# A change to a kernel

A Trainium2 kernel in raw Bass. Each change is traced through the code before it is run; then its result is given, and at the end why.

## The inputs

From the reference program:

~~~python
D_MODEL = 1024
BATCH = 1
SEQ = 256
DEPTH = 2
N_MIXERS = 2
N_SSM_LAYERS = (DEPTH + 1) // 2
N_ATTN_LAYERS = DEPTH // 2
SSM_WIDTH = D_MODEL
SSM_GROUP = 16
SSM_GROUPS = SSM_WIDTH // SSM_GROUP
SSM_STATE = 64
DT_MIN = 1e-3
DT_MAX = 1e-1
HEAD_DIM = 128
N_HEADS = D_MODEL // HEAD_DIM
ATTN_WIDTH = N_HEADS * HEAD_DIM
ROT_DIM = HEAD_DIM // 4
ROPE_THETA = 500000.0
MOBA_BLOCK = 256
MOBA_TOPK = 3
Q_CHUNK = 128
NORM_EPS = 1e-6
MLA_HEADS = 8
MLA_NOPE = 64
MLA_ROPE = 32
MLA_V = 64
MLA_Q_RANK = 256
MLA_KV_RANK = 128
Q_BLOCK = 128
CONV_CH = 512
CONV_WIDTH = 31
RET_HEADS = 4
RET_DK = 128
RET_DV = 256
RET_CHUNK = 128
FFN_HIDDEN = -(-8 * D_MODEL // (3 * 256)) * 256
N_BRANCH = 3
ROPE_BASE = 10000.0
EPS = 1e-6
IN_SPLITS = (MLA_Q_RANK, MLA_KV_RANK, MLA_ROPE, 2 * CONV_CH,
             RET_HEADS * RET_DK, RET_HEADS * RET_DK, RET_HEADS * RET_DV, RET_HEADS * RET_DV,
             N_BRANCH * D_MODEL)
_drawn_inputs = setup_inputs
def setup_inputs(seed=0):
    out = dict(first_inputs(seed))
    for name, value in second_inputs(seed + 1).items():
        if name != "x":
            out[name + "_2"] = value
    return out
def setup_inputs(seed=0):
    import zlib
    import numpy as np
    out = dict(_drawn_inputs(seed))
    spreads = {}
    factors = {'norm_g': 3.538,
     'ssm_a_re': 43.493,
     'ssm_b_glu': 8.0,
     'attn_q_gain': 8.0,
     'attn_k_gain': 8.0,
     'ln_ffn_post_2': 16.783,
     'mla_q_norm_2': 21.819,
     'mla_kv_norm_2': 8.0,
     'conv_ln_g_2': 22.512,
     'conv_ln_b_2': 23.856,
     'ret_gn_g_2': 27.552,
     'ln_mix_post_2': 8.0,
     'ln_ffn_pre_2': 3.658,
     'conv_b_dw_2': 8.0,
     'ret_decay_logits_2': 29.72}
    for name, (base, spread) in spreads.items():
        noise = np.random.default_rng([zlib.crc32(name.encode()), seed]).standard_normal(out[name].shape)
        drawn = base * np.exp(spread * noise) if base else spread * noise
        out[name] = __import__('jax').numpy.asarray(drawn.astype(out[name].dtype))
    for name, factor in factors.items():
        out[name] = (out[name] * factor).astype(out[name].dtype)
    return out
~~~

## The kernel

This version passes the check below. Parts that the changes do not touch are left out, as marked.

~~~python
import math
from contextlib import ExitStack
import numpy as np
import concourse.bass as bass
from concourse import mybir
F32 = mybir.dt.float32
F32R = mybir.dt.float32r
I32 = mybir.dt.int32
ALU = mybir.AluOpType
ACT = mybir.ActivationFunctionType
AX = mybir.AxisListType.X
P = 128
SEQ = 256
TT = SEQ // P
# ... lines 15 to 20 left out
Q = GROUPS // 2
PARTS = 4
PQ = Q // PARTS
PCOLS = D // PARTS
# ... lines 25 to 28 left out
DEPTH2 = 2
MLA_H, NOPE, ROPE, MV = 8, 64, 32, 64
MQK = NOPE + ROPE
QR, KVR = 256, 128
# ... lines 33 to 43 left out
WHOLE = 16
# ... lines 45 to 48 left out
def weight_plan():
    chunks = []
    def add(name, n, width, ktiles):
        slots = [(k, min(2, ktiles - k)) for k in range(0, ktiles, 2)]
        for i in range(n):
            chunks.append((f"{name}{i}", width, slots))
    add("ssm_in.", 4, 512, DT)
    add("glu.", 2, 512, DT)
    add("ssm_out.", 2, 512, DT)
    for i in ATTN_ORDER:
        chunks.append((f"attn_in.{i}", 512, [(k, 2) for k in range(0, DT, 2)]))
    add("attn_out.", 2, 512, DT)
# ... lines 61 to 70 stand in the diff
        add(f"L{l}.ret_o.", 2, 512, DT)
        add(f"L{l}.conv_o.", 2, 512, 4)
        add(f"L{l}.out.", 2, 512, DT)
        add(f"L{l}.ffn.", HID // FCH, 2 * FCH, DT)
        add(f"L{l}.down.", 2, 512, HT)
    slot, off, table, slots = 0, 0, {}, []
    for c, (name, width, parts) in enumerate(chunks):
        table[name] = dict(index=c, width=width, first=slot, n=len(parts))
        for k, nk in parts:
# ... lines 80 to 84 left out
    half = dim // 2
# ... lines 86 to 89 left out
CAUSAL = P + SEQ
# ... lines 91 to 99 left out
def shape_constants():
# ... lines 101 to 112 left out
    base = np.float32(10000.0)
# ... lines 114 to 128 left out
def build(nc, stream, consts, x_in, ssm_ab, ssm_ldt, ssm_bc, rows, qk_gain, positions, decay, conv_p, lat_gain, out):
    table, slots, _ = weight_plan()
    NS = len(slots)
# ... lines 132 to 139 left out
    tiled = ["glu.0", "glu.1", "ssm_out.1", "attn_out.0", "attn_out.1"] + [f"L{l}.{n}.1" for l in range(DEPTH2) for n in ("conv_o", "out", "down")]
# ... lines 141 to 143 left out
    ctx = ExitStack()
    with ctx:
        def sb(name, shape, dt=F32, scope=None):
            return (scope or ctx).enter_context(nc.sbuf_tensor(name, shape, dt))
# ... lines 148 to 154 stand in the diff
            bcq = sb("ssm_by_pair", [P, 4, Q, GROUP], F32, s0)
        with ExitStack() as s0:
            raw = sb("weights_raw", [P, R, SLOT], F32, s0)
        w_lo = sb("weights_lo", [P, R, SLOT], F32R)
        with ExitStack() as s0:
            c_alt = sb("c_mats_alt", [P, 4, PQ, SUB * GROUP], F32, s0)
# ... lines 161 to 167 stand in the diff
            p = n % R0 if n < WHOLE else min(range(R + R_MORE * more), key=lambda p: last_in.get(p, -1))
            place.append(p)
            if n >= WHOLE:
                last_in[p] = n
        loads = [place[:n + 1].count(place[n]) for n in range(NS)]
        before = [max((m for m in range(n) if place[m] == place[n]), default=None) for n in range(NS)]
        for a in begins:
            for p in range(R, R + R_MORE):
                n = min(n for n in range(a + R, NS) if place[n] == p)
                before[n] = max(a, before[n] or 0)
        def high(n, cols):
            return w_hi[:, place[n], cols] if place[n] < R else hi_more[:, place[n] - R, cols]
        def whole(n, cols):
# ... lines 181 to 186 stand in the diff
        hT = sb("h_T", [P, TT, D])
        gains = sb("gains", [P, 2, D])
        junk = sb("junk", [P, D])
# ... lines 190 to 202 left out
        with ExitStack() as s1:
# ... lines 204 to 207 left out
            par = sb("ssm_par", [P, 20, Q], F32, s1)
# ... lines 209 to 256 left out
        with ExitStack() as s4:
# ... lines 258 to 262 left out
            c_hi, c_lo = mo_hi, mo_lo
# ... lines 264 to 271 left out
            gates = sb("gates_T", [P, 3, TT, D], F32, s4)
            with ExitStack() as s5:
                cT = sb("lat_T", [P, TT, QR + KVR + ROPE], F32, s5)
# ... lines 275 to 286 stand in the diff
                m_st = sb("m_stat", [P, 2, 8], F32, s5)
            with ExitStack() as s6:
                r_qk = sb("r_qk_F", [P, RH, 512], F32, s6)
                r_s = sb("r_scores_T", [P, 2, TT, SEQ], F32, s6)
            with ExitStack() as s6:
                sb("conv_rows_offset", [P, 56], F32, s6)
# ... lines 293 to 302 left out
        acc = [[ctx.enter_context(nc.psum_tensor(f"acc{p}{t}", [P, 512], F32)) for t in range(TT)] for p in range(2)]
        turned_bank = [ctx.enter_context(nc.psum_tensor(f"turned{i}", [P, 512], F32)) for i in range(2)]
        mixed_bank = [ctx.enter_context(nc.psum_tensor(f"mixed{i}", [P, 512], F32)) for i in range(2)]
        consts_in, ssm_in = sem("consts_in"), sem("ssm_in")
# ... lines 307 to 322 left out
        hi_made = sem("weights_hi_made")
        lo_made = sem("weights_lo_made")
# ... lines 325 to 399 left out
        mla_copied = sem("mla_copied")
# ... lines 401 to 453 left out
        def split_name(name):
            layer = int(name[1]) if name[0] == "L" else 0
            kind = name.split(".", 1)[1] if name[0] == "L" else name
            base = kind.rstrip("0123456789")
            return layer, base, int(kind[len(base):])
        def reader_of(name, t):
            l, kind, i = split_name(name)
            n = 2 * i + t + 1
            return {
                "ssm_in.": (u_copied, n) if i < 2 else (z_silu, n - 4),
                "glu.": ((glu_biased, 2 * t + i + 1) if name[0] != "L" else
                         (conv_a_copied, 2 * l + t + 1) if i == 0 else (conv_tanh_made, 2 * l + t + 1)),
# ... lines 466 to 473 stand in the diff
                "mla_o.": (mla_weighed, 4 * l + n), "conv_o.": (conv_weighed, 4 * l + n),
                "ret_o.": (ret_weighed, 4 * l + n),
                "out.": (mix_scaled, 4 * l + n), "down.": (ffn_scaled, 4 * l + n),
                "ffn.": (ffn0_hid, TT * l + t + 1) if i == 0 else (ffn_gated if t == 0 else ffn_hid, FFN_F * l + i),
            }[kind]
# ... lines 479 to 518 left out
        def _(pe):
            pos = 0
            acc_user = [None, None]
            mix_user = [None, None]
            def whole_slot(s, par, first, last, tiles=range(TT)):
                pe.wait_ge(raw_in[place[pos]], landed(pos))
                w = s["width"]
                for t in tiles:
                    if first and acc_user[par]:
                        who, value = reader_of(acc_user[par], t)
                        pe.wait_ge(who, value)
                    for kk in range(s["nk"]):
                        k = s["k"] + kk
                        i = pe.matmul(acc[par][t][:, 0:w], f0[:, k, t * P:(t + 1) * P], whole(pos, slice(kk * w, (kk + 1) * w)),
                                      start=first and kk == 0, stop=last and kk == s["nk"] - 1)
                return i
            def wait_turned(n):
                if n > DT // 2:
                    pe.wait_ge(turned_lo, n - DT // 2)
# ... lines 538 to 547 stand in the diff
                    return h2_hi, h2_lo, 0
                if ".conv_o." in chunk:
                    return cf_hi, cf_lo, 0
# ... lines 551 to 564 stand in the diff
                        o = acc[par][m // 2][:, (m % 2) * SEQ:(m % 2 + 1) * SEQ]
# ... lines 566 to 571 stand in the diff
                c = table[s["chunk"]]
                par, w = c["par"], s["width"]
                hi, lo, k0 = f_tiles(s["chunk"])
                first, last = at == c["start"], at == c["end"] - 1
                if t == 0:
                    pe.wait_ge(lo_made, at + 1 - WHOLE)
                if first and acc_user[par]:
                    who, value = reader_of(acc_user[par], t)
                    pe.wait_ge(who, value)
                for kk in range(s["nk"]):
                    k = k0 + s["k"] + kk
                    wh, wl = (f(at, slice(kk * w, (kk + 1) * w)) for f in (high, low))
                    xh, xl = (f[:, k, t * P:(t + 1) * P] for f in (hi, lo))
# ... lines 585 to 589 left out
            def run(n):
                nonlocal pos
                for _ in range(n):
                    s = slots[pos]
                    c = table[s["chunk"]]
                    par = c["par"]
                    first, last = pos == c["start"], pos == c["end"] - 1
                    if pos < WHOLE:
# ... lines 598 to 605 stand in the diff
                    i.then_inc(slot_used, 1)
                    acc_user[par] = s["chunk"]
                    pos += 1
# ... lines 609 to 644 left out
            def turn(name, ktiles, src, ready, feeds=False, behind=1, begin=0):
# ... lines 646 to 653 left out
                for k in range(begin, ktiles, 2):
# ... lines 655 to 658 left out
                    for t in range(TT):
                        who, value = ready(t, k)
                        pe.wait_ge(who, value)
# ... lines 662 to 833 left out
            def heads(tag, n_heads, dk, src_q, src_k, qk, probs, probs_t, base, masked, roped, gap, product, ahead=()):
                for i in range(n_heads + 1):
# ... lines 836 to 852 left out
                    if i < n_heads:
                        pe.wait_ge(qk_copied, done + 1)
                        b = mix(f"{tag}.s{i}", *((scores_masked, done + 1) if masked else (probs_made, 2 * done + 2)))
                        for qt in range(TT):
                            cols = (slice(0, P), slice(P, CAUSAL))[qt] if masked else slice(qt * SEQ, (qt + 1) * SEQ)
# ... lines 858 to 868 left out
            def attn_gap():
                if slots[pos]["chunk"].startswith("attn_out."):
                    pe.wait_ge(attn_lo, slots[pos]["k"] // 2 + 1)
# ... lines 872 to 883 left out
            for l in range(DEPTH2):
# ... lines 885 to 895 left out
                def turned_rope():
                    pe.wait_ge(mla_roped, 2 * TT * (l + 1))
                    b = mix(f"L{l}.mla.qr", qk_copied, HEADS + 2 * l + 1)
                    for n in range(2):
                        for t in range(TT):
                            x = pe.transpose(b[:, n * SEQ + t * P:n * SEQ + (t + 1) * P],
                                             mq[:, t, 4 * n:4 * n + 4, :].rearrange("p h d -> p (h d)"), ident)
                    x.then_inc(mixed, 1)
                    b = mix(f"L{l}.mla.kr", qk_copied, HEADS + 2 * l + 2)
                    for t in range(TT):
# ... lines 906 to 912 stand in the diff
                    for qt in range(TT):
                        for e in range(2):
                            rows_ = slice(NOPE * e, NOPE * (e + 1))
                            pe.matmul(b[e][:, qt * SEQ:(qt + 1) * SEQ], qn[rows_, pair, qt * P:(qt + 1) * P], kn[rows_, pair, :],
# ... lines 917 to 924 left out
                def turned_probs(pair):
                    pe.wait_ge(probs_scaled, 2 * (HEADS + MLA_H * l + 2 * pair + 2))
                    wait_turned(len(turn_at))
                    for e in range(2):
                        probs_at[f"L{l}.{2 * pair + e}"] = pos
                        for qt in range(TT):
                            for kt in range(TT):
                                n = 2 * kt + qt
# ... lines 933 to 939 stand in the diff
                    wait_turned(n - 1)
                    for kt in range(TT):
                        for e in range(2):
                            x = pe.matmul(turned_bank[n % 2][MV * e:MV * (e + 1), 0:SEQ], mv[:, kt, 2 * pair + e, :],
# ... lines 944 to 1053 left out
        def _(sp):
# ... lines 1055 to 1068 left out
            def y_to_rows(qd):
# ... lines 1070 to 1072 left out
                cols = slice(qd * PCOLS, (qd + 1) * PCOLS)
# ... lines 1074 to 1079 left out
            for s, d in enumerate(slots):
                n = d["nk"] * d["width"]
                if s < DT // 2:
                    cols = slice(s * 2 * P, (s + 1) * 2 * P)
                    sp.dma_start(xT[:, :, cols], x_in[:, :, cols]).then_inc(x_in4[s], 16)
# ... lines 1085 to 1099 left out
                sp.dma_start(whole(s, slice(0, n)), src).then_inc(*loaded(s))
            for t in range(TT):
                for h, e in enumerate(halves):
                    sp.wait_ge(x_normed, 8 * DEPTH2 - 3 + 2 * t + h)
# ... lines 1104 to 1106 left out
        def _(act):
            pos = 0
            def make_hi(s):
                n = slots[s]["nk"] * slots[s]["width"]
                if s < WHOLE:
                    return
# ... lines 1113 to 1119 stand in the diff
                splits(p + AHEAD)
                act.wait_ge(mixed, n + 1)
                return mixed_bank[n % 2]
# ... lines 1123 to 1128 left out
            def turn_hi(name, dst, ktiles, scale=1.0, k0=0, begin=0, ahead=AHEAD):
                for k in range(begin, ktiles, 2):
# ... lines 1131 to 1133 left out
                    nk = min(2, ktiles - k)
                    act.activation(dst[:, k0 + k:k0 + k + nk, :], turned_bank[n % 2][:, 0:nk * SEQ].rearrange("p (k t) -> p k t", t=SEQ),
                                   ACT.Copy, scale=scale).then_inc(turned_hi, 1)
# ... lines 1137 to 1145 left out
            def norm_square(name, t, half, ready, value):
                act.wait_ge(ready, value)
# ... lines 1148 to 1150 left out
            def tile_hi(name, t, half, scale=1.0, ahead=AHEAD):
# ... lines 1152 to 1154 left out
                act.activation(f_hi[:, 4 * half:4 * half + 4, t * P:(t + 1) * P],
                               turned_bank[n % 2][:, :].rearrange("p (k t) -> p k t", t=P),
                               ACT.Copy, scale=scale).then_inc(turned_hi, 1)
            def evac(name, tiles=range(TT)):
                l, kind, i = split_name(name)
                cols = slice(i * 512, (i + 1) * 512)
                odd = slice((i % 2) * 512, (i % 2 + 1) * 512)
                who = [reader_of(name, t) for t in range(TT)]
                if kind in ("ssm_out.", "attn_out.", "mla_o.", "conv_o.", "ret_o.") or (kind == "ret." and i < 2):
                    return
                for t in tiles:
                    b = bank_of(act, name, t)
                    read, value = who[t][0], who[t][1]
                    if kind == "ssm_in." and i < 2:
                        act.wait_ge(norm_roots, 1)
                        act.activation(uT[:, t, cols], b, ACT.Copy, scale=stats_of("hn", 6)[:, 2 + t:3 + t]).then_inc(read, 1)
                        act.wait_ge(read, value)
                        act.dma_start(u_scr[2 * JB * i:2 * JB * (i + 1), t * P:(t + 1) * P, :].rearrange("j p d -> p j d"),
                                      uT[:, t, cols].rearrange("p (j d) -> p j d", d=GB * GROUP)).then_inc(u_stored[i], 16)
# ... lines 1174 to 1176 left out
                    elif kind == "attn_in." and i < 4:
# ... lines 1178 to 1180 left out
                        act.activation(sq[:, t, :], b, ACT.Square).then_inc(read, 1)
                    elif kind == "attn_in." and i < 6:
                        act.activation(vT[:, t, odd], b, ACT.Copy).then_inc(read, 1)
                    elif kind == "attn_in.":
                        act.activation(z_heads(i, t), b, ACT.Tanh, scale=0.5).then_inc(attn_z_tanh, 1)
                    elif kind == "lat.":
                        a = stats_of(f"L{l}.lat", 8)
                        act.activation(cT[:, t, :], b, ACT.Copy).then_inc(read, 1)
                        act.wait_ge(read, value)
                        squares(cT[:, t, 0:QR], a[:, t:t + 1], lat_sums, 4 * l + 2 * t + 1)
                        squares(cT[:, t, QR:QR + KVR], a[:, 2 + t:3 + t], lat_sums, 4 * l + 2 * t + 2)
                    elif kind == "glu." and i == 0:
# ... lines 1193 to 1203 stand in the diff
                    elif kind == "ret.":
                        act.activation(ret_g[:, t, odd], b, ACT.Tanh, scale=0.5).then_inc(ret_g_tanh, 1)
                    elif kind == "gate.":
                        act.activation(gates[:, i // 2, t, odd], b, ACT.Tanh, scale=0.5).then_inc(read, 1)
# ... lines 1208 to 1223 left out
            act.dma_start(ab[:, :, :], ssm_ab).then_inc(ssm_in, 16)
# ... lines 1225 to 1244 left out
            act.activation(par[:, 2, :], par[:, 0, :], ACT.Exp).then_inc(ssm_mag, 1)
            act.activation(par[:, 13, :], par[:, 0, :], ACT.Exp, scale=float(SUB)).then_inc(ssm_mag, 1)
            act.wait_ge(angles, 1)
            act.activation(par[:, 3:5, :].rearrange("p a q -> p (a q)"), ang_w[:, 2 * Q:4 * Q], ACT.Sin).then_inc(sines, 1)
# ... lines 1249 to 1259 left out
            act.activation(minus_pi[:, :, :], pw[:, 1, 1:SUB + 1, :], ACT.Copy, scale=-1.0).then_inc(minus_powers_made, 1)
# ... lines 1261 to 1276 left out
            def turned_b(qd, n):
# ... lines 1278 to 1280 left out
                act.activation(b_mat_T[:, n // 2, 4 * (n % 2):4 * (n % 2) + 4, :], b[:, :].rearrange("p (q c) -> p q c", c=P),
                               ACT.Copy).then_inc(b_T_copied, 1)
# ... lines 1283 to 1482 left out
            for l in range(DEPTH2):
# ... lines 1484 to 1564 left out
                for h in range(RH):
                    b = take(f"L{l}.ro{h}")
                    o = (rqT, rkT)[h // 2][:, :, (h % 2) * RDV:(h % 2 + 1) * RDV]
                    act.activation(o, b[:, :].rearrange("p (t e) -> p t e", t=TT), ACT.Copy).then_inc(ret_o_copied, 1)
# ... lines 1569 to 1586 left out
                act.activation(cf_hi[:, :, :].rearrange("p k t -> p (k t)"), flat, ACT.Copy, scale=0.5).then_inc(conv_hi, 1)
# ... lines 1588 to 1593 left out
                for c in range(HT // 2 + 1):
                    if c < HT // 2:
                        run(4)
                    if c == 1:
                        act.activation(h2_hi[:, 0:2, :].rearrange("p k t -> p (k t)"), take(f"L{l}.f0")[:, :],
                                       ACT.Copy, scale=0.5).then_inc(hid_hi, 1)
                    elif c > 1:
                        act.wait_ge(ffn_hid, FFN_F * l + c - 1)
                        act.activation(h2_hi[:, 2 * c - 2:2 * c, :].rearrange("p k t -> p (k t)"), ffn_h[:, (c - 1) % 2, :],
                                       ACT.Copy, scale=0.5).then_inc(hid_hi, 1)
# ... lines 1604 to 1609 left out
        def _(dve):
            count = Count()
            pos = 0
            def make_lo(s):
                n = slots[s]["nk"] * slots[s]["width"]
# ... lines 1615 to 1622 stand in the diff
                splits(p + AHEAD)
                dve.wait_ge(mixed, n + 1)
                return mixed_bank[n % 2]
# ... lines 1626 to 1631 left out
            def turn_lo(name, hi, lo, ktiles, scale=1.0, k0=0, begin=0, ahead=AHEAD):
                for k in range(begin, ktiles, 2):
# ... lines 1634 to 1636 left out
                    nk = min(2, ktiles - k)
                    dve.scalar_tensor_tensor(out=lo[:, k0 + k:k0 + k + nk, :].rearrange("p k t -> p (k t)"),
                                             in0=turned_bank[n % 2][:, 0:nk * SEQ], scalar=scale,
                                             in1=hi[:, k0 + k:k0 + k + nk, :].rearrange("p k t -> p (k t)").bitcast(F32),
                                             op0=ALU.mult, op1=ALU.subtract).then_inc(turned_lo, 1)
# ... lines 1642 to 1647 left out
            def cmul(o_r, o_i, a_r, a_i, b_r, b_i, w):
# ... lines 1649 to 1653 left out
                tt(o_r, w[0], w[1], ALU.subtract).then_inc(dve_steps, count())
# ... lines 1655 to 1662 left out
            def tile_lo(name, t, half, scale=1.0, ahead=AHEAD):
# ... lines 1664 to 1667 left out
                stt(f_lo[part], turned_bank[n % 2][:, :].rearrange("p (k t) -> p k t", t=P), scale,
                    f_hi[part].bitcast(F32), ALU.mult, ALU.subtract).then_inc(turned_lo, 1)
            def evac(name, tiles=range(TT)):
                l, kind, i = split_name(name)
                cols = slice(i * 512, (i + 1) * 512)
                odd = slice((i % 2) * 512, (i % 2 + 1) * 512)
                who = [reader_of(name, t) for t in range(TT)]
                if kind == "attn_in." and i < 4:
                    qk_sums(i)
                    if i % 2 == 0:
                        splits(table[name]["end"] + AHEAD + 1)
                        qk_norm(i)
                        splits(table[name]["end"] + AHEAD + 2)
                        qk_rope(i)
                    return
# ... lines 1683 to 1692 stand in the diff
                for t in tiles:
                    b = bank_of(dve, name, t)
                    read = who[t][0]
                    if kind == "ssm_in.":
                        dve.wait_ge(z_tanh, 2 * (i - 2) + t + 1)
                        stt(zT[:, t, odd], zT[:, t, odd], 1.0, b, ALU.add).then_inc(read, 1)
                    elif kind in ("ssm_out.", "attn_out."):
                        tt(xT[:, t, cols], b, xT[:, t, cols], ALU.add).then_inc(read, 1)
                    elif kind == "attn_in.":
                        dve.wait_ge(attn_z_tanh, 2 * (i - 6) + t + 1)
                        stt(z_heads(i, t), z_heads(i, t), 1.0, b, ALU.add).then_inc(read, 1)
# ... lines 1704 to 1708 left out
                    elif kind == "ret.":
                        dve.wait_ge(ret_g_tanh, 4 * l + 2 * (i - 4) + t + 1)
                        stt(ret_g[:, t, odd], ret_g[:, t, odd], 1.0, b, ALU.add).then_inc(read, 1)
                    elif kind == "mla_o.":
                        stt(gates[:, 0, t, cols], gates[:, 0, t, cols], 1.0, b, ALU.add).then_inc(read, 1)
                    elif kind in ("conv_o.", "ret_o."):
                        n = 1 if kind == "conv_o." else 2
                        stt(gates[:, n, t, cols], gates[:, n, t, cols], 1.0, b, ALU.add).then_inc(read, 1)
                        dve.wait_ge(read, who[t][1])
# ... lines 1718 to 1722 left out
                    elif kind in ("out.", "down."):
                        dve.wait_ge(post_sums, 8 * l + (kind == "down.") * 4 + 2 * i + t + 1)
                        g = gain_row(dve, f"L{l}.mix_post" if kind == "out." else f"L{l}.ffn_post")
                        tt(hT[:, t, cols], b, g[:, cols], ALU.mult).then_inc(read, 1)
                    elif kind == "ffn." and i == 0:
# ... lines 1728 to 1731 left out
                        tt(ffn_h[:, 0, part], ffn_t[:, 0, part], b[:, FCH:2 * FCH], ALU.mult).then_inc(read, 1)
                    elif kind == "ffn." and t == 0:
                        dve.wait_ge(ffn_tanh, FFN_F * l + i)
                        stt(ffn_t[:, i % 2, :], ffn_t[:, i % 2, :], 1.0, b, ALU.add).then_inc(read, 1)
                    elif kind == "ffn.":
                        dve.wait_ge(ffn_gated, FFN_F * l + i)
                        tt(ffn_h[:, i % 2, :], ffn_t[:, i % 2, :], b, ALU.mult).then_inc(read, 1)
# ... lines 1739 to 1743 left out
            def reduced(ang, turns_w, both):
# ... lines 1745 to 1748 left out
                ts(turns_w, turns_w, ROUND, ROUND, ALU.add, ALU.subtract).then_inc(dve_steps, count())
# ... lines 1750 to 1976 left out
            def y_gated(part):
# ... lines 1978 to 1980 left out
                cols = slice(part * PCOLS, (part + 1) * PCOLS)
# ... lines 1982 to 2041 left out
            def post_normed_tail(name, l, kind, gain):
                nonlocal pos
                last = f"L{l}.{kind}1"
# ... lines 2045 to 2100 left out
            def heads(tag, n_heads, stt_, base, masked, gap, extra, out):
                for i in range(n_heads + 1):
                    gap(i, 0)
                    if i < n_heads:
# ... lines 2105 to 2107 left out
                        if masked:
                            src = a_s[:, i % 2, :]
                            stt(src, b[:, 0:CAUSAL], HD ** -0.5, const[:, C_MASK:C_COS1], ALU.mult, ALU.add).then_inc(scores_masked, 1)
                            dve.wait_ge(scores_masked, base + i + 1)
                            dve.tensor_reduce(m[:, 0:1], src[:, 0:P], AX, ALU.max, negate=True)
                            dve.tensor_reduce(m[:, 1:2], src[:, P:CAUSAL], AX, ALU.max, negate=True).then_inc(max_found, 1)
                        else:
                            dve.tensor_reduce(m[:, 0:2], sc, AX, ALU.max, negate=True).then_inc(dve_steps, count())
                            dve.wait_ge(dve_steps, count.n)
                            ts(m[:, 6:8], m[:, 0:2], MQK ** -0.5, None, ALU.mult).then_inc(max_found, 1)
                    extra(i, 0)
                    if i < n_heads:
                        dve.wait_ge(probs_made, 2 * (base + i + 1))
# ... lines 2121 to 2127 left out
            def attn_lo_of(a, n, made):
                dve.wait_ge(attn_hi, made)
                flat = [x[:, a:a + n, :].rearrange("p h q -> p (h q)") for x in (ao_lo, gF, ao_hi)]
                stt(flat[0], flat[1], 0.5, flat[2].bitcast(F32), ALU.mult, ALU.subtract).then_inc(attn_lo, 1)
# ... lines 2132 to 2182 left out
            def latent(l):
                a = stats_of(f"L{l}.lat", 8)
                dve.wait_ge(lat_roots, l + 1)
                dve.wait_ge(layer_params_in, 48 * (l + 1))
                for t in range(TT):
# ... lines 2188 to 2194 stand in the diff
                    c, s = (mla_rot[:, k, t, :].unsqueeze(1).broadcast_to([P, MLA_H, half]) for k in range(2))
                    x1, x2 = mq[:, t, :, 0:half], mq[:, t, :, half:ROPE]
                    w = [rope_w[:, k, :, :] for k in range(4)]
# ... lines 2198 to 2204 left out
                    tt(x1, w[0], w[1], ALU.subtract).then_inc(dve_steps, count())
                    tt(x2, w[2], w[3], ALU.add).then_inc(mla_roped, 1)
                for t in range(TT):
# ... lines 2208 to 2217 left out
                    tt(mk[:, t, :, 0:half], every[0], every[1], ALU.subtract).then_inc(dve_steps, count())
                    tt(mk[:, t, :, half:ROPE], every[2], every[3], ALU.add).then_inc(mla_roped, 1)
            def ret_rope(l, i, t, b, read):
# ... lines 2221 to 2231 left out
                tt(w[3], v[:, :, 0:half], s, ALU.mult).then_inc(read, 1)
                dve.wait_ge(read, 4 * l + 2 * i + t + 1)
                tt(o[:, :, 0:half], w[0], w[1], ALU.subtract).then_inc(dve_steps, count())
# ... lines 2235 to 2379 left out
        def _(pool):
# ... lines 2381 to 2409 left out
            def squared_turn(o, x, done=None):
# ... lines 2411 to 2415 left out
                last = pool.tensor_scalar(o[:, 1, :], par[:, 14, :], 2.0, None, ALU.mult)
# ... lines 2417 to 2463 left out
            for l in range(DEPTH2):
# ... lines 2465 to 2467 left out
                pool.dma_start(latp[:, 0:QR], lat_gain[l, 0:QR].partition_broadcast(P)).then_inc(layer_params_in, 16)
                pool.dma_start(latp[:, QR:QR + KVR], lat_gain[l, QR:QR + KVR].partition_broadcast(P)).then_inc(layer_params_in, 16)
# ... lines 2470 to 2473 left out
                pool.tensor_scalar(a[:, 4:6], a[:, 0:2], 1.0 / QR, EPS, ALU.mult, ALU.add).then_inc(pool_steps, count())
                pool.tensor_scalar(a[:, 6:8], a[:, 2:4], 1.0 / KVR, EPS, ALU.mult, ALU.add).then_inc(pool_steps, count())
# ... lines 2476 to 2509 left out
def lay_out(inputs):
    a = {k: np.asarray(v) for k, v in inputs.items()}
    table, slots, total = weight_plan()
    def weights(name):
        l, kind = (int(name[1]), name.split(".", 1)[1]) if name[0] == "L" else (0, name)
        base = kind.rstrip("0123456789")
# ... lines 2516 to 2525 left out
        if base == "glu.":
            return w_in[:, lat:lat + conv][:, c]
        if base == "ret.":
# ... lines 2529 to 2548 stand in the diff
        if s["chunk"] != last:
            last = s["chunk"]
            block = weights(last)
        rows = block[s["k"] * P:(s["k"] + s["nk"]) * P]
# ... lines 2553 to 2591 left out
~~~

## The check

Each version is built for the chip and then run in the instruction-level simulator with its race detector on. The run must end, and the outputs must be finite and agree with the reference within bounds. A version can fail by a data race, a semaphore race, a deadlock, NaN or inf, wrong values, a read of memory that it has not written, or a refusal by the build. The simulator fills memory that was never written with NaN and refuses most reads of bytes that still belong to an earlier tile.

## Change 1, to the kernel above

~~~diff
--- before.py
+++ after.py
@@ -61,10 +61,8 @@
     for l in range(DEPTH2):
         add(f"L{l}.lat.", 1, QR + KVR + ROPE, DT)
         add(f"L{l}.glu.", 2, 512, DT)
-        add(f"L{l}.uqn.", 1, MLA_H * NOPE, QR // P)
-        add(f"L{l}.uqr.", 1, MLA_H * ROPE, QR // P)
-        add(f"L{l}.ukn.", 1, MLA_H * NOPE, KVR // P)
-        add(f"L{l}.ukv.", 1, MLA_H * MV, KVR // P)
+        add(f"L{l}.uq.", 2, 384, QR // P)
+        add(f"L{l}.ukv.", 2, 512, KVR // P)
         add(f"L{l}.ret.", 6, 512, DT)
         add(f"L{l}.gate.", 6, 512, DT)
         add(f"L{l}.mla_o.", 2, 512, 4)
@@ -148,7 +146,7 @@
         def sem(name):
             return ctx.enter_context(nc.semaphore(name))
         with_channels = [name for name in table if ".ffn." in name or name in ("attn_in.6", "attn_in.7")
-                         or (name[0] == "L" and (".glu." in name or ".uqn." in name or ".ukn." in name))]
+                         or (name[0] == "L" and ".glu." in name)]
         sb("weights_offset", [P, 16])
         with ExitStack() as s0:
             sb("weights_near", [P, R0, SLOT], F32, s0)
@@ -161,7 +159,7 @@
             f0 = sb("hn_F", [P, DT, SEQ], F32, s0)
         w_hi = sb("weights_hi", [P, R, SLOT], F32R)
         begins = [table["attn_in.0"]["start"]] + [table[f"L{l}.lat.0"]["start"] + MLA_END for l in range(DEPTH2)]
-        ends = [table[f"L{l}.uqn.0"]["start"] for l in range(DEPTH2)] + [NS]
+        ends = [table[f"L{l}.uq.0"]["start"] for l in range(DEPTH2)] + [NS]
         place, last_in = [], {}
         for n in range(NS):
             more = any(a + R <= n < b for a, b in zip(begins, ends))
@@ -181,6 +179,17 @@
             return raw[:, place[n], cols] if place[n] < R else raw_more[:, place[n] - R, cols]
         def low(n, cols):
             return w_lo[:, place[n], cols] if place[n] < R else lo_more[:, place[n] - R, cols]
+        def uq_parts(n, half, rope):
+            h = split_name(slots[n]["chunk"])[2]
+            x = whole(n, slice(0, 2 * 4 * MQK)).rearrange("p (k h d) -> p k h d", k=2, h=4)
+            yield half(n, slice(0, 2 * 4 * NOPE)).rearrange("p (k h d) -> p k h d", k=2, h=4), x[:, :, :, 0:NOPE]
+            for k in range(2):
+                o = rope[:, k, 4 * ROPE * h:4 * ROPE * (h + 1)].rearrange("p (e b d) -> p b e d", e=2, b=2)
+                yield o, x[:, k, :, NOPE:].rearrange("p (b e) d -> p b e d", b=2)
+        def by_head(x):
+            return x.rearrange("p (h a d) -> p h a d", h=4, a=2)
+        def by_part(x):
+            return x.rearrange("p (a h d) -> p h a d", a=2, h=4)
         const = sb("consts", [P, N_CONST])
         ident = const[:, C_ID:C_ID + P]
         xT = sb("x_T", [P, TT, D])
@@ -275,12 +284,14 @@
                 cnT = sb("lat_norm_T", [P, TT, QR + KVR], F32, s5)
             r_d = sb("r_decay_T", [P, RH, TT, SEQ], F32, s4)
             with ExitStack() as s5:
+                uqr_hi = sb("uq_rope_hi", [P, QR // P, MLA_H * ROPE], F32R, s5)
+                uqr_lo = sb("uq_rope_lo", [P, QR // P, MLA_H * ROPE], F32R, s5)
                 qn = sb("mla_q_nope_F", [P, MLA_H // 2, SEQ], F32, s5)
-                kn = sb("mla_k_nope_F", [P, MLA_H // 2, SEQ], F32, s5)
                 mq = sb("mla_q_rope_T", [P, TT, MLA_H, ROPE], F32, s5)
                 mk = sb("mla_k_rope_T", [P, TT, 4, ROPE], F32, s5)
                 qr = sb("mla_q_rope_F", [P, 2, SEQ], F32, s5)
                 kr = sb("mla_k_rope_F", [P, SEQ], F32, s5)
+                kn = sb("mla_k_nope_F", [P, MLA_H // 2, SEQ], F32, s5)
                 mv = sb("mla_v_T", [P, TT, MLA_H, MV], F32, s5)
                 m_p = sb("m_probs", [P, 2, TT, SEQ], F32, s5)
                 m_pt = sb("m_probs_T", [P, 2, TT, TT, P], F32, s5)
@@ -466,8 +477,7 @@
                 "ssm_out.": (x_updated, n), "attn_out.": (x_updated, 4 + 2 * t + i + 1),
                 "attn_in.": (squares_made, 2 * QK_NO[i] + t + 1) if i < 4 else (v_copied, n - 8) if i < 6 else (attn_z_silu, n - 12),
                 "lat.": (lat_copied, 2 * l + t + 1),
-                "uqn.": (mla_copied, 8 * l + n), "uqr.": (mla_copied, 8 * l + 2 + n),
-                "ukn.": (mla_copied, 8 * l + 4 + n), "ukv.": (mla_copied, 8 * l + 6 + n),
+                "uq.": (mla_copied, 7 * l + (n - 1 if i else 1)), "ukv.": (mla_copied, 7 * l + 3 + n),
                 "ret.": ((ret_rope_read, 4 * l + n) if i < 2 else (ret_v_copied, 4 * l + n - 4) if i < 4
                          else (ret_g_silu, 4 * l + n - 8)),
                 "gate.": (gate_tanh, 12 * l + n),
@@ -538,10 +548,6 @@
                 else:
                     pe.wait_ge(turned_hi, n)
             def f_tiles(chunk):
-                if ".uqn." in chunk or ".uqr." in chunk:
-                    return c_hi, c_lo, 0
-                if ".ukn." in chunk or ".ukv." in chunk:
-                    return c_hi, c_lo, QR // P
                 if ".mla_o." in chunk:
                     return mo_hi, mo_lo, 0
                 if ".down." in chunk:
@@ -551,14 +557,14 @@
                 if chunk.startswith("attn_out."):
                     return ao_hi, ao_lo, 0
                 return f_hi, f_lo, 0
-            def hidden_slot(s, par, hi, lo, k0, first, last):
+            def hidden_slot(s, par, hi, lo, first, last):
                 if first and acc_user[par]:
                     for t in range(TT):
                         who, value = reader_of(acc_user[par], t)
                         pe.wait_ge(who, value)
                 w = s["width"]
                 for kk in range(s["nk"]):
-                    k = k0 + s["k"] + kk
+                    k = s["k"] + kk
                     for m in range(w // P):
                         cols = slice(kk * w + m * P, kk * w + (m + 1) * P)
                         wh, wl = high(pos, cols), low(pos, cols)
@@ -566,6 +572,37 @@
                         pe.matmul(o, wh, hi[:, k, :], start=first and kk == 0 and m % 2 == 0, stop=False, skip_group_check=True)
                         pe.matmul(o, wl, hi[:, k, :], start=False, stop=False, skip_group_check=True)
                         i = pe.matmul(o, wh, lo[:, k, :], start=False, stop=last and kk == s["nk"] - 1, skip_group_check=True)
+                return i
+            def latent_slot(s, par):
+                _, kind, half = split_name(s["chunk"])
+                q = kind == "uq."
+                pe.wait_ge(lo_made, pos + 1 - WHOLE)
+                for t in range(TT):
+                    who, value = reader_of(acc_user[par], t)
+                    pe.wait_ge(who, value)
+                for kk in range(s["nk"]):
+                    k = kk if q else QR // P
+                    for m in range(2):
+                        cols = slice(kk * SEQ + m * P, kk * SEQ + (m + 1) * P)
+                        wh, wl = high(pos, cols), low(pos, cols)
+                        o = acc[par][0][:, m * SEQ:(m + 1) * SEQ]
+                        pe.matmul(o, wh, c_hi[:, k, :], start=kk == 0 and m == 0, stop=False, skip_group_check=True)
+                        pe.matmul(o, wl, c_hi[:, k, :], start=False, stop=False, skip_group_check=True)
+                        i = pe.matmul(o, wh, c_lo[:, k, :], start=False, stop=kk == s["nk"] - 1, skip_group_check=True)
+                if q and not half:
+                    return i
+                for t in range(TT):
+                    for kk in range(s["nk"]):
+                        k = kk if q else QR // P
+                        xh, xl = (f[:, k, t * P:(t + 1) * P] for f in (c_hi, c_lo))
+                        if q:
+                            wh, wl = uqr_hi[:, kk, :], uqr_lo[:, kk, :]
+                        else:
+                            wh, wl = high(pos, slice(4 * NOPE, 4 * (NOPE + MV))), low(pos, slice(4 * NOPE, 4 * (NOPE + MV)))
+                        o = acc[par][1][:, t * SEQ:(t + 1) * SEQ]
+                        pe.matmul(o, xh, wh, start=t == 0 and kk == 0, stop=False, skip_group_check=True)
+                        pe.matmul(o, xh, wl, start=False, stop=False, skip_group_check=True)
+                        i = pe.matmul(o, xl, wh, start=False, stop=kk == s["nk"] - 1, skip_group_check=True)
                 return i
             def tile_slot(at, t):
                 s = slots[at]
@@ -598,8 +635,10 @@
                         i = whole_slot(s, par, first, last)
                     elif s["chunk"] in with_channels:
                         pe.wait_ge(lo_made, pos + 1 - WHOLE)
-                        hi, lo, k0 = f_tiles(s["chunk"])
-                        i = hidden_slot(s, par, hi, lo, k0, first, last)
+                        hi, lo, _ = f_tiles(s["chunk"])
+                        i = hidden_slot(s, par, hi, lo, first, last)
+                    elif ".uq." in s["chunk"] or ".ukv." in s["chunk"]:
+                        i = latent_slot(s, par)
                     else:
                         for t in range(TT):
                             i = tile_slot(pos, t)
@@ -906,7 +945,7 @@
                         x = pe.transpose(b[:, t * P:(t + 1) * P], mk[:, t, :, :].rearrange("p h d -> p (h d)"), ident)
                     x.then_inc(mixed, 1)
                 def mla_scores(pair):
-                    pe.wait_ge(mla_copied, 8 * l + 6)
+                    pe.wait_ge(mla_copied, 7 * l + 6)
                     pe.wait_ge(qk_copied, HEADS + 2 * (l + 1))
                     heads_of = [2 * pair + e for e in range(2)]
                     b = [mix(f"L{l}.mla.s{h}", probs_made, 2 * (HEADS + MLA_H * l + h + 1)) for h in heads_of]
@@ -933,7 +972,7 @@
                                 x = pe.transpose(turned_bank[e][:, n * P:(n + 1) * P], m_p[:, e, qt, kt * P:(kt + 1) * P], ident)
                         x.then_inc(mla_probs_turned, 1)
                 def mla_product(pair):
-                    pe.wait_ge(mla_copied, 8 * (l + 1))
+                    pe.wait_ge(mla_copied, 7 * (l + 1))
                     pe.wait_ge(probs_T_copied, HEADS + MLA_H * l + 2 * pair + 2)
                     n = len(turn_at)
                     turn_at[f"L{l}.mla.pair{pair}"] = (n, pos)
@@ -1113,7 +1152,14 @@
                 act.wait_ge(raw_in[place[s]], landed(s))
                 if s < WHOLE + R:
                     act.wait_ge(slot_used, WHOLE)
-                act.activation(high(s, slice(0, n)), whole(s, slice(0, n)), ACT.Copy).then_inc(hi_made, 1)
+                if ".uq." in slots[s]["chunk"]:
+                    for o, x in uq_parts(s, high, uqr_hi):
+                        i = act.activation(o, x, ACT.Copy)
+                    i.then_inc(hi_made, 1)
+                elif ".ukv." in slots[s]["chunk"]:
+                    act.activation(by_part(high(s, slice(0, n))), by_head(whole(s, slice(0, n))), ACT.Copy).then_inc(hi_made, 1)
+                else:
+                    act.activation(high(s, slice(0, n)), whole(s, slice(0, n)), ACT.Copy).then_inc(hi_made, 1)
             splits = splitter(make_hi)
             def take(name):
                 n, p = mix_at[name]
@@ -1193,11 +1239,15 @@
                         act.activation(conv_part(t), b.rearrange("p (k t) -> p k t", t=SEQ), ACT.Copy, scale=0.5).then_inc(read, 1)
                     elif kind == "glu.":
                         act.activation(conv_t[:, t, :], b, ACT.Tanh, scale=0.5).then_inc(read, 1)
-                    elif kind in ("uqn.", "ukn."):
-                        act.activation((qn if kind == "uqn." else kn)[:, 2 * t:2 * t + 2, :].rearrange("p h q -> p (h q)"), b,
+                    elif kind in ("uq.", "ukv.") and t == 0:
+                        act.activation((qn if kind == "uq." else kn)[:, 2 * i:2 * i + 2, :].rearrange("p h q -> p (h q)"),
+                                       acc[table[name]["par"]][0][:, :], ACT.Copy).then_inc(read, 1)
+                    elif kind == "uq." and i == 1:
+                        act.activation(mq[:, :, :, :].rearrange("p t h d -> p (t h d)"), acc[table[name]["par"]][1][:, :],
                                        ACT.Copy).then_inc(read, 1)
-                    elif kind in ("uqr.", "ukv."):
-                        act.activation((mq if kind == "uqr." else mv)[:, t, :, :].rearrange("p h d -> p (h d)"), b,
+                    elif kind == "ukv.":
+                        act.activation(mv[:, :, 4 * i:4 * i + 4, :],
+                                       acc[table[name]["par"]][1][:, :].rearrange("p (t h d) -> p t h d", t=TT, h=4),
                                        ACT.Copy).then_inc(read, 1)
                     elif kind == "ret." and i < 4:
                         act.activation(rv[:, t, odd], b, ACT.Copy).then_inc(read, 1)
@@ -1615,8 +1665,16 @@
                 if s < WHOLE:
                     return
                 dve.wait_ge(hi_made, s + 1 - WHOLE)
-                dve.tensor_tensor(low(s, slice(0, n)), whole(s, slice(0, n)), high(s, slice(0, n)).bitcast(F32),
-                                  ALU.subtract).then_inc(lo_made, 1)
+                if ".uq." in slots[s]["chunk"]:
+                    for (o, x), (h, _) in zip(uq_parts(s, low, uqr_lo), uq_parts(s, high, uqr_hi)):
+                        i = dve.tensor_tensor(o, x, h.bitcast(F32), ALU.subtract)
+                    i.then_inc(lo_made, 1)
+                elif ".ukv." in slots[s]["chunk"]:
+                    dve.tensor_tensor(by_part(low(s, slice(0, n))), by_head(whole(s, slice(0, n))),
+                                      by_part(high(s, slice(0, n))).bitcast(F32), ALU.subtract).then_inc(lo_made, 1)
+                else:
+                    dve.tensor_tensor(low(s, slice(0, n)), whole(s, slice(0, n)), high(s, slice(0, n)).bitcast(F32),
+                                      ALU.subtract).then_inc(lo_made, 1)
             splits = splitter(make_lo)
             def take(name):
                 n, p = mix_at[name]
@@ -1683,10 +1741,10 @@
                 if kind == "lat.":
                     latent(l)
                     return
-                if kind == "uqr.":
+                if kind == "uq." and i == 1:
                     mla_rope(l)
                     return
-                if (kind in ("uqn.", "ukn.", "ukv.", "gate.") or (kind == "ssm_in." and i < 2)
+                if (kind in ("uq.", "ukv.", "gate.") or (kind == "ssm_in." and i < 2)
                         or (kind == "attn_in." and i < 6) or (kind == "ret." and 2 <= i < 4)
                         or (kind == "glu." and name[0] == "L" and i == 0)):
                     return
@@ -2188,7 +2246,7 @@
                     stt(cnT[:, t, 0:QR], cT[:, t, 0:QR], a[:, 4 + t:5 + t], latp[:, 0:QR]).then_inc(dve_steps, count())
                     stt(cnT[:, t, QR:QR + KVR], cT[:, t, QR:QR + KVR], a[:, 6 + t:7 + t], latp[:, QR:QR + KVR]).then_inc(lat_rows, 1)
             def mla_rope(l):
-                dve.wait_ge(mla_copied, 8 * l + 4)
+                dve.wait_ge(mla_copied, 7 * l + 3)
                 half = ROPE // 2
                 dve.wait_ge(conv_in, 2 * (l + 1))
                 for t in range(TT):
@@ -2529,20 +2587,12 @@
             return w_in[:, lat + conv:lat + conv + ret][:, c]
         if base == "gate.":
             return w_in[:, lat + conv + ret:][:, c]
-        uq, ukv = a["mla_w_uq_2"][l].reshape(QR, MLA_H, MQK), a["mla_w_ukv_2"][l].reshape(KVR, MLA_H, NOPE + MV)
-        if base == "uqn.":
-            return uq[:, :, 0:NOPE].reshape(QR, -1)
-        if base == "uqr.":
-            order = [4 * n + 2 * (j % 2) + j // 2 for n in range(2) for j in range(4)]
-            return uq[:, order, NOPE:].reshape(QR, -1)
-        if base == "ukn.":
-            return ukv[:, :, 0:NOPE].reshape(KVR, -1)
-        if base == "ukv.":
-            return ukv[:, :, NOPE:].reshape(KVR, -1)
+        if base == "uq.":
+            return a["mla_w_uq_2"][l][:, 384 * i:384 * (i + 1)]
         if base == "ffn.":
             f = slice(FCH * i, FCH * (i + 1))
             return np.concatenate([a["ffn_w_gate_2"][l][:, f], a["ffn_w_up_2"][l][:, f]], axis=1)
-        return a[{"mla_o.": "mla_w_o_2", "conv_o.": "conv_w_pw_2", "ret_o.": "ret_w_o_2",
+        return a[{"ukv.": "mla_w_ukv_2", "mla_o.": "mla_w_o_2", "conv_o.": "conv_w_pw_2", "ret_o.": "ret_w_o_2",
                   "out.": "w_out_2", "down.": "ffn_w_down_2"}[base]][l][:, c]
     parts, block, last = [], None, None
     for s in slots:
~~~

### Trace

1. Hunks in order.
- `weight_plan`: `uqn/uqr/ukn/ukv` become `uq.` (2 chunks, width 384, 2 k-tiles) and `ukv.` (2 chunks, width 512, 1 k-tile).
- `with_channels`: only `.glu.` remains from the second block's latent part.
- `ends`: names `uq.0`.
- New views `uq_parts`, `by_head`, `by_part`.
- SBUF: `uqr_hi` and `uqr_lo` ([P,2,256], F32R) added, `kn` moved.
- `reader_of`: `mla_copied` goes from 8 to 7 per layer.
- PE: `f_tiles` loses its c cases, `hidden_slot` loses k0, `latent_slot` is new, `run` dispatches to it. Waits become 7l+6 and 7(l+1).
- ACT `make_hi` and DVE `make_lo`: scattered or permuted splits.
- ACT `evac`: `qn`, `kn`, `mq`, `mv` taken from two banks per chunk, for `uq.0` from one.
- DVE `evac`, `mla_rope`: 7l+3.
- `lay_out`: raw column blocks of `mla_w_uq_2` and `mla_w_ukv_2`; the host head permutation `order` is removed.

2. Slot counts. Before, each of the four chunks had one slot (ktiles 2,2,1,1). Now `uq.0`, `uq.1` have one slot with nk=2, and `ukv.0`, `ukv.1` one slot with nk=1. Four slots and four chunks again, so the `MLA_END` offset and chunk parity keep their meaning. Columns per slot are 768 and 512, below the 1024 that a 512-wide two-tile slot already uses.

3. Does `mla_copied` add up? The increments are: `uq.0` t=0 gives 1; `uq.1` t=0 gives 2 and t=1 gives 3; `ukv.0` gives 4 and 5; `ukv.1` gives 6 and 7. `reader_of` for `uq.` with i=0 gives 7l+1 for both t; i=1 has n=3,4, giving 2,3. `ukv.` gives 3+n = 4,5,6,7. `mla_scores` needs both halves of `kn`, the last at 6: it waits 7l+6. `mla_product` needs all of `mv`: 7. `mla_rope` needs `mq`: 3. For l=1 these become 13, 14 and 10. All agree.

4. PSUM banks in `latent_slot`. For `uq.0` only `acc[par][0]` is written: m=0 at columns 0..255 with start on kk=0, m=1 at 256..511 without start. By the Trainium skill's PSUM page, the first `first_mm` clears the bank's bits, so m=1's first matmul overwrites and later ones add. `acc[par][1]` for `uq.1` starts only at t=0, kk=0; t=1's columns find clear bits likewise. The reuse question: `ukv.0` takes the parity of `uq.0` and writes its bank 1, waiting only for 7l+1. Bank 1's last reader there belonged to the chunk before `uq.0`, whose t=0 and t=1 readers `uq.0` waited for, so nothing is left reading. `uq.1` and `ukv.1` wait for both readers of their predecessors.

5. Matmul operands. `wh` for nope is `high(pos, kk*256+m*128 ...)`, 128 stationary columns against `c_hi[:, k, :]` of 256. For tokens, `xh` is 128 columns and the moving operand is 256 wide: `uqr_hi[:, kk, :]`, or slot columns 256..511. `q and not half` returns early, so rope products run only in `uq.1`, after `lo_made` reaches pos + 1 - WHOLE; that count covers `uq.0`'s split too. The three split instructions carry one increment on the last, and the skill calls the ACT and VectorE queues strict FIFO, so the count follows the last of them.

6. `ukv` split. `by_head` reads column h·128+a·64+d as [h,a,d]; `by_part` writes a·256+h·64+d as [h,a,d]. Both views have the same axis order, so nope lands in 0..255 and v in 256..511. `evac` reads bank 1 as (t h d) with h=4 into `mv[:, :, 4i:4i+4, :]`: t stride 256, correct.

7. `uq` nope split. The raw view is (k h d) with h=4, d=96; the target is 512 columns as (k h d) with d=64. Both are [P,2,4,64]. For kk=1, m=1 the slot columns are 384..511, which is k=1, heads 2 and 3. `qn[:, 2i:2i+2]` gets four heads per half, matching the old layout.

8. `uq` rope split. Does it reproduce the host's removed permutation? The old line is `order = [4 * n + 2 * (j % 2) + j // 2 ...]`: position 0 held head 0, position 1 head 2, position 2 head 1, position 3 head 3. So `mq` positions were 0,2,1,3,4,6,5,7.
The new target is `rearrange("p (e b d) -> p e b d", e=2, b=2)`: index [i,j] is position 2i+j. The new source is `rearrange("p (b e) d -> p b e d", b=2)`: index [i,j] is head 2i+j. Copies pair axes by place, not by letter. So [0,1] writes position 1 from head 1, and [1,0] writes position 2 from head 2. The permutation is the identity. The letters name a transposition, but the source is never put into e, b order.
`make_lo` uses the same `uq_parts`, so hi and lo agree with each other and hide nothing as NaN.

9. Does a consumer undo this? `evac` copies bank 1 straight into `mq` as (t h d). `mla_rope` rotates every head alike. `turned_rope`, unchanged, transposes `mq[:, t, 4n:4n+4, :]`, so position j lands on partitions 32j of `qr`. `mla_scores` uses rows `NOPE * e` for nope; its rope matmul lines are left out but are not in the diff, so they still expect the old order (e=0 heads in positions 0 and 1, partitions 0..63). Head 1 of each group of four therefore meets head 2's rotated query, and the reverse. Heads 1, 2, 5 and 6 in both layers get finite but wrong scores. The query gain is scaled by 21.819, so the rope term is not small, and the softmax would shift visibly.

10. Could something fail earlier? `uqr_hi` occupies the front of the second `s5` region, which starts after `r_d`; `r_d`'s 8192 bytes exceed the 3328+3072 of `cT` and `cnT`, so the split does not overlay those. `r_qk` of the s6 scope aliases the region, as it did with `qn`, whose last read comes after the `uq.` matmuls. Older buffers under that region, and how far AHEAD reaches, are left out. Layer 1's split comes a whole layer after layer 0's reads. Growth is 4 KiB in a scope whose peak cannot be formed here. The ACT chain for `uq.0` with t=1 falls past the printed branches; the remaining branches are left out.

11. Weighing. The head order in step 8 is certain on every schedule and nothing printed compensates for it. A race from the new buffer's aliasing or a space refusal is only possible. The version is expected to run to the end with finite outputs that disagree with the reference.

Verdict before the run: it gives wrong values (chance of passing: 5 in 100).

### Result

The version failed with a data race.

~~~text
RaceCondition: Single-core race (core 0)
READ(weights_raw) without proper synchronization with prior op WRITE(weights_lo) which is DVE instruction #465, but this READ is only synchronized with DVE instructions through #456.
Prior Instruction I-11569 : DVE TensorTensor wait:S[weights_hi_made]>=69 out=[dt.float32r@weights_lo_set+2048:[[6144, 128], [1, 512]]] in=[dt.float32@weights_raw_set+2048:[[6144, 128], [96, 8], [1, 64]], dt.float32@weights_hi_set+2048:[[6144, 128], [1, 512]]] op=AluOpType.subtract 
Current Instruction I-11570 : DVE TensorTensor out=[dt.float32r@uq_rope_lo_set:[[512, 128], [32, 2], [64, 2], [1, 32]]] in=[dt.float32@weights_raw_set+2112:[[6144, 128], [96, 4], [1, 32]], dt.float32@uq_rope_hi_set:[[512, 128], [32, 2], [64, 2], [1, 32]]] op=AluOpType.subtract 
~~~

## Trying a fix

DVE subtract I-11570 reads `weights_raw` from +2112 for `uq_rope_lo`, unsynchronized with I-11569 (DVE #465), which wrote `weights_lo` +2048..2559; its sync reaches only #456. `w_lo` is allocated after the scope of `raw` closes, so the two share bytes. `uq_parts` yields nope first: its packed 512 columns overwrite the raw rope columns (64..95 and on) before the rope parts read them. A wait alone would keep lost data. Rope must be read first, then nope, with a wait between. Nope then packs forward, each write at or behind its read. The `ukv` split has the same slip within one instruction: head 0's v goes to 256..319, where head 2's raw nope is still unread. Its low half needs columns 512..1023, unused in that slot.

~~~diff
--- before.py
+++ after.py
@@ -183,8 +183,8 @@
             h = split_name(slots[n]["chunk"])[2]
             x = whole(n, slice(0, 2 * 4 * MQK)).rearrange("p (k h d) -> p k h d", k=2, h=4)
-            yield half(n, slice(0, 2 * 4 * NOPE)).rearrange("p (k h d) -> p k h d", k=2, h=4), x[:, :, :, 0:NOPE]
             for k in range(2):
                 o = rope[:, k, 4 * ROPE * h:4 * ROPE * (h + 1)].rearrange("p (e b d) -> p b e d", e=2, b=2)
                 yield o, x[:, k, :, NOPE:].rearrange("p (b e) d -> p b e d", b=2)
+            yield half(n, slice(0, 2 * 4 * NOPE)).rearrange("p (k h d) -> p k h d", k=2, h=4), x[:, :, :, 0:NOPE]
         def by_head(x):
             return x.rearrange("p (h a d) -> p h a d", h=4, a=2)
@@ -585,5 +585,6 @@
                     for m in range(2):
                         cols = slice(kk * SEQ + m * P, kk * SEQ + (m + 1) * P)
-                        wh, wl = high(pos, cols), low(pos, cols)
+                        off = 0 if q else s["width"]
+                        wh, wl = high(pos, cols), low(pos, slice(off + cols.start, off + cols.stop))
                         o = acc[par][0][:, m * SEQ:(m + 1) * SEQ]
                         pe.matmul(o, wh, c_hi[:, k, :], start=kk == 0 and m == 0, stop=False, skip_group_check=True)
@@ -599,5 +600,5 @@
                             wh, wl = uqr_hi[:, kk, :], uqr_lo[:, kk, :]
                         else:
-                            wh, wl = high(pos, slice(4 * NOPE, 4 * (NOPE + MV))), low(pos, slice(4 * NOPE, 4 * (NOPE + MV)))
+                            wh, wl = high(pos, slice(4 * NOPE, 4 * (NOPE + MV))), low(pos, slice(s["width"] + 4 * NOPE, 2 * s["width"]))
                         o = acc[par][1][:, t * SEQ:(t + 1) * SEQ]
                         pe.matmul(o, xh, wh, start=t == 0 and kk == 0, stop=False, skip_group_check=True)
@@ -1667,9 +1668,12 @@
                 dve.wait_ge(hi_made, s + 1 - WHOLE)
                 if ".uq." in slots[s]["chunk"]:
-                    for (o, x), (h, _) in zip(uq_parts(s, low, uqr_lo), uq_parts(s, high, uqr_hi)):
+                    for j, ((o, x), (h, _)) in enumerate(zip(uq_parts(s, low, uqr_lo), uq_parts(s, high, uqr_hi))):
+                        if j == 2:
+                            i.then_inc(dve_steps, count())
+                            dve.wait_ge(dve_steps, count.n)
                         i = dve.tensor_tensor(o, x, h.bitcast(F32), ALU.subtract)
                     i.then_inc(lo_made, 1)
                 elif ".ukv." in slots[s]["chunk"]:
-                    dve.tensor_tensor(by_part(low(s, slice(0, n))), by_head(whole(s, slice(0, n))),
+                    dve.tensor_tensor(by_part(low(s, slice(n, 2 * n))), by_head(whole(s, slice(0, n))),
                                       by_part(high(s, slice(0, n))).bitcast(F32), ALU.subtract).then_inc(lo_made, 1)
                 else:
~~~

Both rope parts now read intact raw columns, and the wait on `dve_steps` orders their reads before the overwriting nope part, which carries `lo_made` last. The `ukv` low half moves within its own slot, so no space or slot count changes; TensorE reads it at the same shift. The message's output steps 32 then 64 against input step 96 show heads 0,1,2,3 going to positions 0,2,1,3, as needed. The remaining risk is the early write of `uqr_hi` over an unprinted tenant. Chance of passing: 77 in 100.

The patched version passed the check.

The pass shows that reading rope before packing nope, with the wait between, removes the reported race, and that the values agree, so `uqr_hi` met no reported conflict. The patch cures the fault and keeps the raw layouts. Neither the added `dve_steps` wait nor the `ukv` shift was tested alone, so neither is proven necessary for the check; the patched version was not run on a chip. It gives up the upper half of each `ukv` low slot. That the next raw load over those bytes waits until TensorE has read them rests on lines left out of the print; only the pass speaks for it.

## Why change 1 failed

Deciding rules: the aliasing comes from the code. That a later read on the same engine needs a wait comes from the Trainium skill's VectorE page, by which the DRAIN does not make a same-engine read-after-write safe. Here a wait alone would have ordered the read after its data was destroyed.

The passing kernel subtracted in place with one pattern for output and input, in one instruction, so each element was read before its own write.

A chip would be harmed: overwritten raw values give wrong rope low parts.

The trace in hindsight. Steps 5 to 7 checked the split's shapes and counts but never where `low` lies. Step 5 let "strict FIFO" settle the increment without asking whether one split instruction destroys the next one's input. Step 10 examined aliasing only for `uqr_hi`. The printed scope around `raw`, followed at once by `w_lo`, showed the overlay. Step 6 likewise missed the in-place permutation of `ukv`.

Step 8, the finding, is false. The target's output order is b, e, so index [b,e] is position 2e+b, while the source index is head 2b+e. Head 1 goes to position 2 and head 2 to position 1, which is exactly the removed `order`. The message's output pattern `[32, 2], [64, 2]` confirms it. Step 9's finding of wrong scores and the wrong values expected in step 11 fall with it. Step 11 also expected the run to end, and saw a possible race only in the new buffer's aliasing, while the race lay between `w_lo` and `raw`. The patched version keeps these rearranges and its values agree with the reference.

To carry over. When an in-place elementwise step is split into several instructions or given different input and output layouts, check whether the output buffer shares bytes with the input, and whether any later read needs bytes already overwritten.
